# A change to a kernel

A Trainium2 kernel in raw Bass. Each change is traced through the code before it is run; then its result is given, and at the end why.

## The inputs

From the reference program:

~~~python
D_MODEL = 1024
BATCH = 1
SEQ = 512
DEPTH = 2
DEC_BATCH = 8
DEC_SEQ = 4
PAST_LEN = 256
PAGE_SIZE = 128
N_EVEN = (DEPTH + 1) // 2
N_ODD = DEPTH // 2
A_WIDTH = D_MODEL // 4
A_KERNEL = 3
DIL_GROUPS = ((128, 1), (512, 4), (2048, 16))
N_GROUPS_B = len(DIL_GROUPS)
HEADS_PER_GROUP = 4
HEAD_DIM = 64
B_QKV = N_GROUPS_B * HEADS_PER_GROUP * HEAD_DIM
B_OUT = HEADS_PER_GROUP * HEAD_DIM
IN_COLS = 3 * A_WIDTH + 3 * B_QKV
MIX_OUT = A_WIDTH + B_OUT
C_WIDTH = D_MODEL
C_KERNEL = 31
N_EXPERT_GROUPS = 4
EXPERTS_PER_GROUP = 8
N_EXPERTS = N_EXPERT_GROUPS * EXPERTS_PER_GROUP
TOP_K_IN_GROUP = 2
D_EXPERT = D_MODEL // 4
RMS_EPS = 1e-6
LN_EPS = 1e-5
NEG_INF = -1e30
kernel_name = "hybrid_shortconv_dilated_conformer_hmoe_step"
~~~

The reference program's inputs, by name, type and shape:

~~~text
x_prompt: float32 [1, 512, 1024]
x_sample: float32 [8, 4, 1024]
state_shortconv: float32 [1, 8, 2, 256]
cache_kv_w128: float32 [1, 8, 128, 2, 4, 64]
cache_kv_w512: float32 [1, 8, 256, 2, 4, 64]
cache_kv_w2048: float32 [1, 8, 256, 2, 4, 64]
state_conformer: float32 [1, 8, 30, 1024]
g_mix: float32 [2, 1024]
g_ffn: float32 [2, 1024]
g_final: float32 [1024]
w_in: float32 [1, 1024, 3072]
conv_a_w: float32 [1, 3, 256]
w_out: float32 [1, 512, 1024]
w_pw1: float32 [1, 1024, 2048]
b_pw1: float32 [1, 2048]
dw_w: float32 [1, 31, 1024]
dw_b: float32 [1, 1024]
ln_g: float32 [1, 1024]
ln_b: float32 [1, 1024]
w_pw2: float32 [1, 1024, 1024]
b_pw2: float32 [1, 1024]
w_router_group: float32 [2, 1024, 4]
b_router_group: float32 [2, 4]
w_router_expert: float32 [2, 1024, 32]
b_router_expert: float32 [2, 32]
w_gate: float32 [2, 32, 1024, 256]
w_up: float32 [2, 32, 1024, 256]
w_down: float32 [2, 32, 256, 1024]
~~~

## The kernel

This version passes the check below. Parts that the changes do not touch are left out, as marked.

~~~python
from contextlib import ExitStack
import concourse.bass as bass
import numpy as np
from concourse import mybir
F32 = mybir.dt.float32
BF16 = mybir.dt.bfloat16
I32 = mybir.dt.int32
ALU = mybir.AluOpType
ACT = mybir.ActivationFunctionType
AX = mybir.AxisListType
P = 128
D = 1024
KD = D // P
SEQ = 512
DEC_B, DEC_T = 8, 4
SAMPLES = DEC_B * DEC_T
TOK = SEQ + SAMPLES
# ... lines 18 to 44 left out
UP = SEQ + CK - 1
# ... lines 46 to 77 left out
A_ST = A_PT + 2 * 512
A_NB = A_YT + 4 * TOK
# ... lines 80 to 84 left out
PAIRS = [(kind, u, c) for c in range(2) for kind in range(2) for u in range(2)]
# ... lines 86 to 112 left out
def program(nc, x_in, w_mix0, kv_in, w_out, w_pw1, w_pw2, w_moe, smalls, consts, masks, rows, st_a, st_c,
            y_out, k_out, v_out, ua_p_out, ua_s_out, uc_p_out, uc_s_out):
    ctx = ExitStack()
    with ctx:
# ... lines 117 to 120 left out
        xn_dram = nc.dram_tensor("normed_rows", (TOK, D), F32, kind="Internal").ap()
        ys_dram = nc.dram_tensor("expert_outputs", (4 * TOK, 512), F32, kind="Internal").ap()
        spare_dram = nc.dram_tensor("spare_rows", (JOB, 32), F32, kind="Internal").ap()
        ring = sb("ring", [P, SLOTS, SLOT])
        X = sb("X", [P, TILES, D])
# ... lines 126 to 140 left out
        psum = ctx.enter_context(nc.psum_tensor("psum", [P, 8, 512], F32))
# ... lines 142 to 186 left out
        s_done = sem("s_done")
        max_ready = sem("max_ready")
        exp_done = sem("exp_done")
# ... lines 190 to 281 left out
        sc = [[view(A_SC + 1024 * b + 512 * hh, 512) for hh in range(2)] for b in range(2)]
        pT = [view(A_PT + 512 * b, 512) for b in range(2)]
        stt = view(A_ST, 64, "p (s k t h) -> p s k t h", s=2, k=2, t=4)
        moved = view(A_NB, 256)
        shares = view(A_NB + 256, 96)
# ... lines 287 to 347 left out
        def tiles_of(call):
            return list(enumerate(ODD_ORDER if call % 2 else range(TILES)))
# ... lines 350 to 402 left out
        def spans(n):
            kind, u, _ = PAIRS[n]
            ends = (P, 3 * P) if kind == 0 and u == 0 else (2 * P, 4 * P)
            return [(2 * u, 0, ends[0]), (2 * u + 1, ends[0], ends[1])]
        @block.sync
        def _(sp):
            def tokens_in(i):
                sp.dma_start(X[0:ROWS[i], i, :], x_in[P * i:P * i + ROWS[i], :]).then_inc(tile_in[i], 16)
# ... lines 411 to 519 left out
            sp.dma_start(uc_p_out, cu[:, :, SEQ:UP]).then_inc(outs_done, 16)
# ... lines 521 to 528 left out
        def _(pool):
# ... lines 530 to 542 left out
            for g in range(GROUPS):
                for r in range(2):
                    for hh in range(2):
                        for bb in range(2):
                            src = qkT[64 * hh:64 * hh + 64, 2 * g + r, SEQ:TOK].rearrange(
                                "p (q b i) -> p q b i", q=4, b=2)[:, :, bb, :]
                            c = 16 * bb + 4 * (2 * r + hh)
                            dst = qbd[64 * hh:64 * hh + 64, g, r, :, :].rearrange(
# ... lines 551 to 663 left out
            for c in range(KD):
# ... lines 665 to 667 left out
                rows_ = cs[:, c, :, :]
                windows = bass.AP(rows_.tensor, rows_.offset, [rows_.ap[0], [US, DEC_B], [1, DEC_T], [1, CK]])
# ... lines 670 to 682 left out
        def _(act):
            links = [0]
            def link(ins):
                links[0] += 1
                ins.then_inc(act_link, 1)
                act.wait_ge(act_link, links[0])
            def norm(call):
                act.wait_ge(stats_set, 1)
                nc.scalar.activation(stat[:, 1, 7:8], eps[:, 0:1], ACT.Sqrt)
                for s, i in tiles_of(call):
# ... lines 693 to 703 left out
                        t.then_inc(spread_kept, 1)
                    wait_residual(act, call, s, i)
                    link(nc.scalar.activation(xn[0:r, :], X[0:r, i, :], ACT.Square,
                                              accum_out=stat[0:r, 0, i:i + 1]))
                    nc.scalar.activation(stat[0:r, 1, i:i + 1], stat[0:r, 0, i:i + 1], ACT.Sqrt, scale=1.0 / D,
                                         bias=eps[0:r, 0:1]).then_inc(root_ready, 1)
                    if call < 4:
                        act.wait_ge(inv_ready, TILES * call + s + 1)
                        nc.scalar.activation(xn[0:r, :], X[0:r, i, :], ACT.Copy,
                                             scale=stat[0:r, 2, i:i + 1]).then_inc(xn_ready, 1)
                    if call % 2:
                        act.wait_ge(xn_ready, TILES * call + s + 1)
                        act.dma_start(xn_dram[P * i:P * i + r, :], xn[0:r, :]).then_inc(moe.xn_out[s % 2], 16)
            norm(0)
            def copy_pair(q):
                scale = SCALE if q < 2 else 1.0
                act.wait_ge(half_product, product(q, "p1"))
                nc.scalar.activation(of_pair(q, 0, 1), psum[:, mix_bank(q, "p1"), 0:HALF], ACT.Copy, scale=scale
                                     ).then_inc(mix_copied, 1)
                act.wait_ge(half_product, product(q, "p5"))
                nc.scalar.activation(of_pair(q, 1, 1), psum[:, mix_bank(q, "p5"), 0:HALF], ACT.Copy, scale=scale
                                     ).then_inc(mix_copied, 1)
            for m in range(23):
                b = proj_bank(m)
                if m == 20:
                    act.wait_ge(ss_max, 1)
                    nc.scalar.activation(ps, ps, ACT.Exp, bias=vec[:, 0:1], accum_out=vec[:, 1:2]).then_inc(ss_exp, 1)
                if 19 <= m <= 20:
                    continue
                if 2 <= m < 12:
                    if m % 2 == 0:
                        copy_pair(m // 2 - 1)
                    if m == 11:
                        act.wait_ge(proj_kept, 12)
                        act.dma_start(k_out, qkT[:, 6:12, :]).then_inc(outs_done, 16)
                    continue
                act.wait_ge(proj_done, m + 1)
                if m == 16:
                    for q in range(4):
                        t = nc.scalar.activation(vS[0:SAMPLES, 4, 192 * q:192 * q + 192],
                                                 psum[32 * q:32 * q + 32, b, 0:192], ACT.Copy)
                        if q < 3:
                            link(t)
                    t.then_inc(proj_kept, 1)
                    continue
                if 12 <= m < 16:
                    link(nc.scalar.activation(vS[:, m - 12, 0:256], psum[:, b, 0:256], ACT.Copy))
                    nc.scalar.activation(vS[:, m - 12, 256:768], psum[:, b + 1, :], ACT.Copy).then_inc(proj_kept, 1)
                    continue
                dst = qkT[:, m, :] if m < 12 else (aIn[:, m - 17, :] if m < 19 else gB[:, m - 21, :])
                nc.scalar.activation(dst.rearrange("p (h t) -> p h t", h=2), psum[:, b:b + 2, 0:HALF],
                                     ACT.Copy, scale=SCALE if m < 6 else 1.0).then_inc(proj_kept, 1)
                if m == 17:
                    act.wait_ge(proj_kept, 17)
                    act.dma_start(v_out[0:SEQ, 0:256].rearrange("(i p) c -> p i c", p=P), vS[:, 0:4, 0:256]
                                  ).then_inc(outs_done, 16)
                    act.dma_start(v_out[0:SEQ, 256:768].rearrange("(p r) c -> p r c", r=4), vS[:, 0:4, 256:768]
                                  ).then_inc(outs_done, 16)
                    act.dma_start(v_out[SEQ:TOK, :], vS[0:SAMPLES, 4, :]).then_inc(outs_done, 16)
            act.wait_ge(u_made, 6)
            act.dma_start(ua_p_out, uP[:, :, SEQ:SEQ + 2]).then_inc(outs_done, 16)
            act.dma_start(ua_s_out, uS[:, :, :, 4:6]).then_inc(outs_done, 16)
            for n, (kind, _, c) in enumerate(PAIRS):
                if n >= 2:
                    act.wait_ge(pt_done, 2 * n - 2)
                for hh in range(2):
                    h = 2 * c + hh
                    act.wait_ge(max_ready, 2 * n + hh + 1)
                    for t, lo, hi in spans(n):
                        nc.scalar.activation(sc[n % 2][hh][:, lo:hi], psum[:, hh, lo:hi], ACT.Exp,
                                             bias=stt[:, 0, kind, t, h:h + 1],
                                             accum_out=stt[:, 1, kind, t, h:h + 1]).then_inc(exp_done, 1)
                if n == 0:
                    act.wait_ge(samples_turned, 1)
                    nc.scalar.activation(view(A_PTC, 384), psum[:, 6, 0:384], ACT.Copy).then_inc(ss_kept, 1)
                    nc.scalar.activation(view(A_PTC + 384, P, parts=64), psum[0:64, 6, 384:512], ACT.Copy
                                         ).then_inc(ss_kept, 1)
                    nc.scalar.activation(view(A_PTN, 384, parts=32), psum[0:32, 7, 0:384], ACT.Copy
                                         ).then_inc(ss_kept, 1)
                if n == 3:
# ... lines 784 to 795 stand in the diff
                nc.scalar.activation(g4, g4, ACT.Exp).then_inc(moe.exps, 1)
                act.wait_ge(moe.shifts, 2 * n + 2)
                nc.scalar.activation(vec[:, 30:35], vec[:, 25:30], ACT.Exp).then_inc(moe.exps, 1)
                nc.scalar.activation(vec[:, 62:63], eps[:, 0:1], ACT.Silu)
                act.sem_inc(ex[n].kept, 1)
                act.wait_ge(moe.jobs, n + 1)
                def silu(it, u, first):
                    act.wait_ge(moe.gu_done, MSLOTS * it + (EXPERTS * n + u + 1))
                    if not first or u:
                        act.wait_ge(moe.act_ready, MSLOTS * it + (EXPERTS * n + u))
                    nc.scalar.activation(sg, psum[:, u % 2, 0:P], ACT.Silu).then_inc(moe.sg_ready, 1)
                def keep_y(it, u, first):
                    b = u % 3
                    act.wait_ge(moe.down_done, MSLOTS * it + (EXPERTS * n + u + 1))
                    if not first or u >= 3:
                        act.wait_ge(moe.y_out[b], 32 * it + 16 * (n * len(range(b, EXPERTS, 3)) + u // 3))
                    nc.scalar.activation(yj[b], psum[:, 4 + u % 2, :], ACT.Copy).then_inc(moe.y_kept, 1)
                def further(it, u):
                    def count(what):
                        return act.value_load(jt[0:1, bass.ds(MSLOTS * it + (EXPERTS * what + u), 1)],
                                                min_val=0, max_val=MORE)
                    chunks = count(0)
                    with act.If(chunks > 0):
                        before = count(1)
                        with act.Fori(0, chunks) as c:
                            act.wait_ge(ex[n].gu, before + c + 1)
                            nc.scalar.activation(more_act(n, 0), psum[:, 6, 0:P], ACT.Silu).then_inc(ex[n].sg, 1)
                            act.wait_ge(ex[n].out, 16 * (before + c) + 16)
                            act.sem_inc(moe.seen, 1)
                            act.wait_ge(ex[n].down, before + c + 1)
                            nc.scalar.activation(ye, psum[:, 6, :], ACT.Copy).then_inc(ex[n].kept, 1)
                def body(it, first, jobs):
                    for u in range(jobs):
                        if later(first, u):
                            further(it, u - 1)
                        silu(it, u, first)
                        if later(first, u):
                            keep_y(it, u - 1, first)
                over_experts(act, body)
                further(EXPERTS // MSLOTS, EXPERTS % MSLOTS - 1)
                keep_y(EXPERTS // MSLOTS, EXPERTS % MSLOTS - 1, False)
                if n == 1:
                    act.dma_start(gfin, rows[1:2, :].to_broadcast([P, D])).then_inc(row_in, 16)
                further_chunks, before_last = (act.value_load(jt[0:1, o:o + 1], min_val=0, max_val=MORE)
                                               for o in (EXPERTS - 1, 2 * EXPERTS - 1))
                for b in range(3):
                    act.wait_ge(moe.y_out[b], 16 * (n + 1) * len(range(b, EXPERTS, 3)))
                act.wait_ge(ex[n].out, 16 * (before_last + further_chunks) + 16)
                act.sem_inc(moe.all_out, 1)
            act.wait_ge(outs_done, 16 * 6)
            norm(1)
            experts(0)
            norm(2)
            def keep_sconv(c):
                act.wait_ge(sconv_summed, c + 1)
                out = cT[:, c, SEQ:TOK]
                nc.scalar.activation(out, out, ACT.Identity, bias=sv[:, V_DWB + c:V_DWB + c + 1]
                                     ).then_inc(sconv_kept, 1)
            def keep_parts(n):
                act.wait_ge(part_done, n + 1)
                if n:
                    act.wait_ge(pe_conv_done, n)
                nc.scalar.activation(parts, psum[:, 4:8, :], ACT.Copy).then_inc(part_kept, 1)
            def keep_pe_conv(n):
                c = PE_CONV[n]
                act.wait_ge(pe_conv_done, n + 1)
                nc.scalar.activation(cT[:, c, 0:SEQ], psum[:, 4, :], ACT.Identity,
                                     bias=sv[:, V_DWB + c:V_DWB + c + 1]).then_inc(pe_conv_kept, 1)
            def first_tap(c):
                act.wait_ge(u_ready, c + 1)
                nc.scalar.activation(cT[:, c, 0:SEQ], cu[:, c, 0:SEQ], ACT.Identity,
# ... lines 867 to 893 left out
            for h, (lo, hi) in enumerate(LN_PART):
# ... lines 895 to 907 left out
        def _(dve):
            links = [0]
            def link(ins):
                links[0] += 1
                ins.then_inc(dve_link, 1)
                dve.wait_ge(dve_link, links[0])
# ... lines 914 to 919 left out
            def norm(call, update):
                hT = hT_of(call)
                ahead = call == 2
                order = [i for _, i in tiles_of(call)]
# ... lines 924 to 948 left out
            def norm_and_route(call, done):
                n = call // 2
                logits, pick_group, pick_first, pick_second, places = routing(n)
                def update(s, h):
                    i = ODD_ORDER[s]
                    r = ROWS[i]
                    cols = slice(512 * h, 512 * h + 512)
                    if call == 3 and h == 0:
                        link(nc.vector.tensor_tensor(X[0:r, i, :], X[0:r, i, :], brow[0:r, :], ALU.add))
# ... lines 958 to 963 left out
                    nc.vector.tensor_tensor(X[0:r, i, cols], X[0:r, i, cols], src, ALU.add).then_inc(x_half, 1)
# ... lines 965 to 1052 left out
                dve.wait_ge(half_product, product(q, "p6"))
                add_product(of_pair(q, 0, 1), "p6", q, of_pair(q, 0, 1))
                dve.wait_ge(mix_summed, summed(f"u2_{q}"))
                add_product(of_pair(q, 1, 0), "p7", q, of_pair(q, 0, 1))
                dve.wait_ge(mix_copied, 2 * q + 2)
                dve.wait_ge(mix_summed, summed(f"u3_{q}"))
                t5 = of_pair(q, 1, 1)
                mix("u4", of_pair(q, 0, 1), of_pair(q, 0, 1), t5, ALU.add)
                mix("c22", t5, t5, of_pair(q, 1, 0), ALU.add)
                dve.wait_ge(mix_summed, summed(f"c22_{q}"))
                add_product(of_pair(q, 1, 0), "p4", q, of_pair(q, 1, 0))
                if q < 4:
                    sum_of("s2", q + 1)
                dve.wait_ge(half_product, product(q, "p3"))
                add_product(of_pair(q, 0, 1), "p3", q, of_pair(q, 0, 1))
                dve.wait_ge(mix_summed, summed(f"c12_{q}"))
                dve.sem_inc(proj_kept, 2)
                if q < 4:
                    sum_of("s4", q + 1)
            for c in range(2):
                b = proj_bank(19 + c)
                dve.wait_ge(proj_done, 20 + c)
                dve.wait_ge(proj_kept, 18 + c)
                if c == 0:
                    dve.wait_ge(state_a_in, 16)
                    dve.wait_ge(pool_link, 1)
                nc.vector.tensor_tensor(uP[:, c, 2:2 + HALF], psum[:, b, 0:HALF], aIn[:, c, 0:HALF],
                                        ALU.mult).then_inc(u_made, 1)
                nc.vector.tensor_tensor(uP[:, c, 2 + HALF:2 + SEQ], psum[:, b + 1, 0:SEQ - HALF],
                                        aIn[:, c, HALF:SEQ], ALU.mult).then_inc(u_made, 1)
                nc.vector.tensor_tensor(
                    uS[:, c, :, 2:6], psum[:, b + 1, SEQ - HALF:HALF].rearrange("p (b t) -> p b t", b=DEC_B),
                    aIn[:, c, SEQ:TOK].rearrange("p (b t) -> p b t", b=DEC_B), ALU.mult).then_inc(u_made, 1)
            dve.wait_ge(sample_products, 1)
            link(nc.vector.tensor_tensor(ps[:, 0:CACHED], psum[:, 6, 0:CACHED], cst[:, C_SM:C_SM + CACHED], ALU.add))
            link(nc.vector.tensor_tensor(ps[:, CACHED:544], psum[:, 7, 0:96], cst[:, C_SM + CACHED:C_SM + 544],
                                         ALU.add))
            nc.vector.tensor_reduce(vec[:, 0:1], ps, AX.X, ALU.max, negate=True).then_inc(ss_max, 1)
            dve.wait_ge(ss_exp, 1)
            link(nc.vector.reciprocal(vec[:, 2:3], vec[:, 1:2]))
            nc.vector.tensor_scalar(ps, ps, vec[:, 2:3], None, ALU.mult).then_inc(ss_norm, 1)
            nc.vector.tensor_reduce(fold, ident.rearrange("p (g c) -> p c g", g=4), AX.X, ALU.add
                                    ).then_inc(fold_made, 1)
            def short_tap(c, j):
                yp = yT[:, c, 0:SEQ]
                ys = yT[:, c, SEQ:TOK].rearrange("p (b t) -> p b t", b=DEC_B)
                w = sv[:, V_CA + 3 * c + j:V_CA + 3 * c + j + 1]
                for dst, src in ((yp, uP[:, c, j:j + SEQ]), (ys, uS[:, c, :, j:j + 4])):
                    if j == 0:
                        link(nc.vector.tensor_scalar(dst, src, w, None, ALU.mult))
                    else:
                        link(nc.vector.scalar_tensor_tensor(out=dst, in0=src, scalar=w, in1=dst,
                                                            op0=ALU.mult, op1=ALU.add))
            def short_gate(c):
                nc.vector.tensor_tensor(yT[:, c, :], yT[:, c, :], gB[:, c, :], ALU.mult).then_inc(ya_made, 1)
            def keep_samples():
                dve.wait_ge(samples_turned, 2)
                for r in range(2):
                    for hh in range(2):
                        for bb in range(2):
                            c = P * (2 * bb + r)
                            src = psum[64 * hh:64 * hh + 64, 7, c:c + P].rearrange("p (q c) -> p q c", q=4)
                            o = 16 * bb + 4 * (2 * r + hh)
                            dst = yT[64 * hh:64 * hh + 64, 2 + r, SEQ:TOK].rearrange(
                                "p (q b t) -> p q b t", q=4, b=2)[:, :, bb, :]
                            nc.vector.tensor_copy(dst, src[:, :, o:o + 4]).then_inc(so_kept, 1)
            def maxima(n, hh):
                kind, u, c = PAIRS[n]
                h = 2 * c + hh
                dve.wait_ge(s_done, 2 * n + hh + 1)
                if (kind, u) == (0, 0):
                    link(nc.vector.tensor_reduce(stt[:, 0, 0, 0, h:h + 1], psum[:, hh, 0:P], AX.X, ALU.max,
                                                 negate=True))
                    nc.vector.tensor_reduce(stt[:, 0, 0, 1, h:h + 1], psum[:, hh, P:3 * P], AX.X, ALU.max,
                                            negate=True).then_inc(max_ready, 1)
                else:
                    nc.vector.tensor_reduce(stt[:, 0, kind, 2 * u:2 * u + 2, h],
                                            psum[:, hh, :].rearrange("p (t k) -> p t k", t=2),
                                            AX.X, ALU.max, negate=True).then_inc(max_ready, 1)
            def keep_turned(n):
                w = spans(n)[1][2]
                for hh in range(2):
                    dve.wait_ge(pt_done, 2 * n + hh + 1)
                    if n:
                        dve.wait_ge(o_done, n)
                    nc.vector.tensor_copy(pT[hh][:, 0:w], psum[:, 2 + hh, 0:w]).then_inc(pt_kept, 1)
            dve.wait_ge(u_made, 6)
            for n in range(8):
                maxima(n, 0)
                maxima(n, 1)
                if n:
                    keep_turned(n - 1)
                if n == 4:
                    keep_samples()
                if n % 4 < 3:
                    short_tap(n // 4, n % 4)
                else:
                    dve.wait_ge(proj_kept, 21)
                    short_gate(n // 4)
            keep_turned(7)
            dve.wait_ge(exp_done, 32)
            dve.wait_ge(stats_moved, 1)
            picked = moved[:, 0:128].rearrange("p (a r h) -> p a r h", a=8, r=4)
            other = moved[:, 128:160].rearrange("p (i s h) -> p i s h", i=4, s=2)
            least = shares[:, 32:48].rearrange("p (t h) -> p t h", t=4)
            total = shares[:, 48:64].rearrange("p (t h) -> p t h", t=4)
            part = shares[:, 0:32].rearrange("p (k t h) -> p k t h", k=2, t=4)
            mass = shares[:, 64:96].rearrange("p (k t h) -> p k t h", k=2, t=4)
            link(nc.vector.tensor_tensor(picked, psum[:, 0, 0:128].rearrange("p (a r h) -> p a r h", a=8, r=4),
                                         bcast(cst[:, C_MOD:C_MOD + 4][:, None, :, None], [P, 8, 4, 4]), ALU.mult))
            link(nc.vector.tensor_reduce(moved[:, 128:160].rearrange("p (a h) -> p a h", a=8),
                                         picked.rearrange("p a r h -> p a h r"), AX.X, ALU.add))
            link(nc.vector.tensor_tensor(least, stt[:, 0, 0, :, :], other[:, :, 0, :], ALU.min))
            link(nc.vector.tensor_tensor(part[:, 0, :, :], least, stt[:, 0, 0, :, :], ALU.subtract))
            nc.vector.tensor_tensor(part[:, 1, :, :], least, other[:, :, 0, :], ALU.subtract).then_inc(max_ready, 1)
            dve.wait_ge(exp_done, 33)
            link(nc.vector.tensor_tensor(mass[:, 0, :, :], part[:, 0, :, :], stt[:, 1, 0, :, :], ALU.mult))
            link(nc.vector.tensor_tensor(mass[:, 1, :, :], part[:, 1, :, :], other[:, :, 1, :], ALU.mult))
            link(nc.vector.tensor_tensor(total, mass[:, 0, :, :], mass[:, 1, :, :], ALU.add))
            link(nc.vector.reciprocal(total, total))
            dve.wait_ge(qbd_made, 27)
            by_pair = share_rows.rearrange("p (t c k x) -> p c k t x", t=4, c=2, k=2)
            for c in range(2):
                mine = slice(2 * c, 2 * c + 2)
                nc.vector.tensor_tensor(by_pair[:, c, :, :, 0:2], part[:, :, :, mine],
                                        bcast(total[:, None, :, mine], [P, 2, 4, 2]), ALU.mult
                                        ).then_inc(share_ready, 1)
            dve.wait_ge(share_spread, 1)
            nc.vector.tensor_copy(share_cols, psum[:, 1, :]).then_inc(share_ready, 1)
            for c in range(2):
                y = yT[:, 2 + c, 0:SEQ]
                near, far = (view(A_SC + 1024 * c + 512 * k, 512) for k in range(2))
                dve.wait_ge(share_spread, c + 2)
                dve.wait_ge(o_copied, c + 1)
                dve.wait_ge(o_done, 8)
                link(nc.vector.tensor_tensor(y, psum[:, SHARE_BANK[2 * c], :], near, ALU.mult))
                link(nc.vector.tensor_tensor(
                    pT[c].rearrange("p (j r) -> p j r", r=4),
                    psum[:, SHARE_BANK[2 * c + 1], :].rearrange("p (j r) -> p j r", r=4),
                    far.rearrange("p (r j) -> p j r", r=4), ALU.mult))
                nc.vector.tensor_tensor(y, y, pT[c], ALU.add).then_inc(o_kept, 1)
            def combine(n):
                def update(i):
                    r = ROWS[i]
                    if i == 0:
# ... lines 1198 to 1200 left out
                    for k in range(2):
# ... lines 1202 to 1205 left out
                        nc.vector.scalar_tensor_tensor(out=X[0:r, i, :], in0=yg[i][0:r, D * k:D * k + D],
                                                       scalar=cw[0:r, ODD_ORDER.index(i), k:k + 1],
                                                       in1=X[0:r, i, :],
# ... lines 1209 to 1211 left out
            def routing(n):
# ... lines 1213 to 1241 left out
                def red(out, a, op):
                    link(nc.vector.tensor_reduce(out, a, AX.X, op))
# ... lines 1244 to 1282 left out
                def shares():
# ... lines 1284 to 1291 left out
                def places():
# ... lines 1293 to 1340 left out
                    shares()
                def tables(lo, hi):
# ... lines 1343 to 1347 left out
                    for e in range(2):
                        half = slice(64 * e, 64 * e + 64)
# ... lines 1350 to 1418 left out
            def glu(c):
# ... lines 1420 to 1429 left out
                link(nc.vector.scalar_tensor_tensor(out=cu[:, c, CK - 1 + HALF:UP], in0=psum[:, b + 1, 0:SEQ - HALF],
                                                    scalar=ba, in1=s[:, HALF:SEQ], op0=ALU.add, op1=ALU.mult))
                nc.vector.scalar_tensor_tensor(
                    out=cs[:, c, :, CK - 1:US], in1=s[:, SEQ:TOK].rearrange("p (b t) -> p b t", b=DEC_B),
                    in0=psum[:, b + 1, SEQ - HALF:HALF].rearrange("p (b t) -> p b t", b=DEC_B),
                    scalar=ba, op0=ALU.add, op1=ALU.mult).then_inc(u_ready, 1)
            def conv(c, lo, hi):
                out = cT[:, c, 0:SEQ]
# ... lines 1438 to 1440 left out
                for j in range(lo, hi):
                    w = sv[:, V_DW + CK * c + j:V_DW + CK * c + j + 1]
                    src = cu[:, c, j:j + SEQ]
# ... lines 1444 to 1449 left out
            def sample_sums(c):
                dve.wait_ge(sconv_made, c + 1)
                nc.vector.tensor_reduce(cT[:, c, SEQ:TOK].rearrange("p (b t) -> p b t", b=DEC_B), win[c % 2],
                                        AX.X, ALU.add).then_inc(sconv_summed, 1)
# ... lines 1454 to 1459 left out
            for h, (lo, hi) in enumerate(LN_PART):
# ... lines 1461 to 1465 left out
            for h, (lo, hi) in enumerate(LN_PART):
# ... lines 1467 to 1484 left out
            for i in range(TILES):
# ... lines 1486 to 1490 left out
                nc.vector.scalar_tensor_tensor(out=view(D * i, D, parts=r), in0=X[0:r, i, :],
# ... lines 1492 to 1494 left out
        def _(pe):
            mm, tr = nc.tensor.matmul, nc.tensor.transpose
            pe.wait_ge(ident_in, 16)
            def turn(call, s, halves=(0, 1)):
# ... lines 1499 to 1502 left out
                for h in halves:
# ... lines 1504 to 1508 left out
                    for k in range(4):
                        cols = slice(P * (4 * h + k), P * (4 * h + k) + P)
                        t = tr(psum[:, turn_bank(call, s, h), P * k:P * k + r],
                               X[0:r, i, cols] if call % 2 else xn_of(call, s, i)[0:r, cols], ident[0:r, 0:r])
                    t.then_inc(turned, 1)
            def stay_warm(times, bank=0):
                for _ in range(times):
# ... lines 1516 to 1537 left out
            def sample_scores():
# ... lines 1539 to 1550 left out
                for g in range(GROUPS):
                    for bb in range(2):
                        for r in range(2):
                            for q in range(4):
                                t = mm(psum[32 * q:32 * q + 32, 7, 32 * g:32 * g + 32], qbd[:, g, r, 2 * q + bb, :],
                                       qkT[:, 6 + 2 * g + r, SEQ:TOK], start=bb + r == 0, stop=bb + r == 2,
# ... lines 1557 to 1594 left out
            for m in range(23):
                b = proj_bank(m)
                if 2 <= m < 12:
                    if m in (2, 6):
                        pe.wait_ge(dense_w[m // 6], 16)
                    if m % 2 == 0:
                        pair_products(m // 2 - 1)
                    continue
                if m == 21:
                    sample_scores()
                chunk = 0 if m < 6 else 1 if m < 12 else 2 if m < 17 else 3
                if m in (2, 6, 12, 17):
                    pe.wait_ge(dense_w[chunk], 16)
                if m >= 3:
                    p = m - 3
                    if m == 12:
                        pe.wait_ge(mix_summed, summed("u3_4"))
                    else:
                        pe.wait_ge(proj_kept, 12 if m < 15 else min(p + 1, 19) if p < 21 else p - 1)
                    if p in (19, 20):
                        pe.wait_ge(u_made, 3 * (p - 18))
                w = ring[:, chunk, :].rearrange("p (k c) -> p k c", k=KD)
                if m == 16:
                    for k in range(KD):
                        for q in range(4):
                            t = mm(psum[32 * q:32 * q + 32, b, 0:192], hT[:, k, SEQ:TOK],
                                   w[:, k, 192 * q:192 * q + 192], start=k == 0, stop=k == KD - 1,
                                   tile_position=(0, 32 * q))
                elif 12 <= m < 16:
                    i = m - 12
                    for k in range(KD):
                        mm(psum[:, b, 0:256], hT[:, k, P * i:P * i + P], w[:, k, 0:256], start=k == 0, stop=k == KD - 1)
                    for k in range(KD):
                        t = mm(psum[:, b + 1, :], hT[:, k, i:SEQ:4], w[:, k, 256:768], start=k == 0, stop=k == KD - 1)
                else:
                    for h in range(1 if m < 2 else 0, 2):
                        t = proj_half(m, h)
                t.then_inc(proj_done, 11 if m == 12 else 1)
            def sample_turns():
                pe.wait_ge(ss_norm, 1)
                for t_, (rows_, _) in enumerate(VT):
                    tr(psum[0:rows_, 6, P * t_:P * t_ + P], ps[:, P * t_:P * t_ + rows_], ident)
                for g in range(GROUPS):
                    t = tr(psum[0:32, 7, P * g:P * g + P], ps[:, CACHED + 32 * g:CACHED + 32 * g + 32], ident)
                t.then_inc(samples_turned, 1)
            def sample_outs(bb):
                pe.wait_ge(ss_kept, 3)
                for s_, (rows_, g) in enumerate([(SAMPLES, g) for g in range(GROUPS)] + VT):
                    for q in range(4):
                        new = s_ < GROUPS
                        w = view((A_PTN if new else A_PTC) + P * (s_ if new else s_ - GROUPS) + 32 * q, 32, parts=rows_)
                        v = vS[0:SAMPLES, 4, 256 * g:256 * g + 256] if new else v_of(2 * q + bb)[0:rows_, s_ - GROUPS, :]
                        t = mm(psum[32 * q:32 * q + 32, 6, 256 * bb:256 * bb + 256], w, v, start=s_ == 0,
                               stop=s_ == GROUPS + 3, tile_position=(0, 32 * q))
                if bb:
                    t.then_inc(sample_products, 1)
            def sample_outs_turned():
                pe.wait_ge(so_sum, 1)
                for c in range(4):
                    t = tr(psum[:, 7, P * c:P * c + P], view(A_OS + P * c, P), ident)
                t.then_inc(samples_turned, 1)
            def scores(n):
                kind, _, c = PAIRS[n]
# ... lines 1658 to 1680 stand in the diff
                for hh in range(2):
                    pe.wait_ge(exp_done, 4 * n + 2 * hh + 2)
                    if n:
                        pe.wait_ge(pt_kept, 2 * n + hh - 1)
                    for b in range(spans(n)[1][2] // P):
                        t = tr(psum[:, 2 + hh, P * b:P * b + P], sc[n % 2][hh][:, P * b:P * b + P], ident)
                    t.then_inc(pt_done, 1)
            def weighted(n):
                kind, _, c = PAIRS[n]
                pe.wait_ge(pt_kept, 2 * n + 2)
                if n == 0:
                    pe.wait_ge(u_made, 6)
                if n == 4:
                    pe.wait_ge(so_kept, 8)
                for t_, lo, hi in spans(n):
                    for b, at in enumerate(range(lo, hi, P)):
                        tile_, g = (t_, 1 + b) if kind else (t_ + 1 - (hi - at) // P, 0)
                        for hh in range(2):
                            v = 256 * g + 64 * (2 * c + hh)
                            t = mm(psum[64 * hh:64 * hh + 64, 4 + 2 * c + kind, P * t_:P * t_ + P],
                                   vS[:, tile_, v:v + 64], pT[hh][:, at:at + P], start=b == 0, stop=at + P == hi)
                t.then_inc(o_done, 1)
            scores(0)
            for n in range(8):
                if n == 3:
                    sample_outs_turned()
                if n < 7:
                    scores(n + 1)
                if n == 0:
                    sample_turns()
                turned_scores(n)
                if n:
# ... lines 1713 to 1719 stand in the diff
            for i in range(4):
# ... lines 1721 to 1726 stand in the diff
                for k in range(blocks):
                    if call == 3:
                        pe.wait_ge(swish_done, k + 1)
                    for q in range(4):
                        t = mm(psum[32 * q:32 * q + 32, b, 0:256], src[:, k, SEQ:TOK],
                               weights(k, q // 2)[:, 256 * (q % 2):256 * (q % 2) + 256],
                               start=k == 0, stop=k == blocks - 1, tile_position=(0, 32 * q))
                t.then_inc(done, 1)
            pe.wait_ge(later_w[2], 32)
            pe.wait_ge(ya_made, 2)
            pe.wait_ge(so_kept, 8)
            project_samples(1, 2, yT, 4, out_weights, wo_done)
            pe.wait_ge(share_ready, 2)
            for t_ in range(4):
                t = tr(psum[:, 1, P * t_:P * t_ + P], share_rows[:, P * t_:P * t_ + P], ident)
            t.then_inc(share_spread, 1)
            pe.wait_ge(share_ready, 3)
            pe.wait_ge(qbd_made, 27)
            for g in range(4):
                if g == 3:
                    pe.wait_ge(spread_kept, 1)
                rows_ = slice(32 * g, 32 * g + 32)
                t = mm(psum[:, SHARE_BANK[g], :], spread_of[rows_, :], share_cols[rows_, :], start=True, stop=True,
                       tile_position=(32 * g, 0))
                if g % 2:
                    t.then_inc(share_spread, 1)
            def project(call, src, blocks, weights, done, after_first=None):
                n = call // 2
                for s, i in tiles_of(call):
                    r, b = ROWS[i], 2 * (s % 2)
                    if s >= 2:
                        pe.wait_ge(x_half, 10 * n + 2 * (s - 2) + 2)
                    if s == 0 and call == 3:
                        project_samples(call, b, src, blocks, weights, done)
                        after_first()
                    for h in range(2 if s else 0):
                        for k in range(blocks):
                            if call == 3 and s == 3 and h == 0:
                                pe.wait_ge(swish_done, KD + k + 1)
                            if h and k == blocks // 2:
                                router(call, s - 1)
                                if s == TILES - 1:
                                    turn(call, s, (0,))
                            t = mm(psum[0:r, b + h, :], src[:, k, P * i:P * i + r], weights(k, h),
                                   start=k == 0, stop=k == blocks - 1)
                        t.then_inc(done, 1)
                        if h == 0:
                            if s == 1 and call == 3:
                                pe.wait_ge(std_ready, 2)
                            turn(call, s - 1)
                turn(call, TILES - 1, (1,))
                router(call, TILES - 1)
            def router(call, s):
                n, i = call // 2, ODD_ORDER[s]
                r = ROWS[i]
                pe.wait_ge(rw_made, n + 1)
                for k in range(KD):
                    if k % 4 == 0:
                        pe.wait_ge(hT_ready, 10 * call + 2 * s + 1 + k // 4)
                    o = V_RW + 64 * (KD * n + k)
                    t = mm(psum[0:r, 4, 36 * s:36 * s + 36], turned_tile(s)[:, k, 0:r], sv[:, o:o + 36],
                           start=k == 0, stop=k == KD - 1)
                t.then_inc(moe.logits, 1)
# ... lines 1790 to 1794 left out
            def experts(n):
# ... lines 1796 to 1827 left out
                def turn_rows(it, v, first=False):
# ... lines 1829 to 1831 left out
                    rows_ = xg[v % 3].rearrange("t (d k) -> t k d", k=KD)
                    for k in range(KD):
                        o = P * (k % 4)
                        t = tr(psum[:, 3 + 4 * (k // 4), o:o + P], rows_[:, k, :], ident)
# ... lines 1836 to 1853 left out
                def turn_more_rows(chunk):
                    pe.wait_ge(ex[n].rows, 16 * chunk + 16)
                    pe.sem_inc(moe.seen, 1)
                    rows_ = xe.rearrange("t (d k) -> t k d", k=KD)
                    for k in range(KD):
                        t = tr(psum[:, 7, JOB * k:JOB * k + JOB], rows_[:, k, :], ident[0:JOB, 0:JOB])
# ... lines 1860 to 1950 left out
            def conv_parts(n):
# ... lines 1952 to 1956 left out
                for j in range(CK):
                    s = j % 4
                    for i in range(4):
                        t = mm(psum[32 * s:32 * s + 32, 4 + i, :], diags(n)[32 * i:32 * i + 32, j, :],
                               cu[32 * i:32 * i + 32, c, j:j + SEQ], start=j < 4, stop=j >= CK - 4,
# ... lines 1962 to 1970 left out
            def mean(k):
                wait_conv(pe, k)
                for h, (lo, hi) in enumerate(LN_PART):
# ... lines 1974 to 2051 left out
def kernel(**inputs):
# ... lines 2053 to 2057 left out
    arrays["x_in"] = cat([a["x_prompt"].reshape(SEQ, D), a["x_sample"].reshape(SAMPLES, D)])
# ... lines 2059 to 2064 left out
    for b in range(DEC_B):
        o = KV * (b % 3)
        for g, c in enumerate(caches):
# ... lines 2068 to 2072 left out
        v = [c[b, :, 1].reshape(KEYS[g], 256) for g, c in enumerate(caches)]
        for t, part in enumerate((v[0], v[1][0:P], v[1][P:], v[2])):
# ... lines 2075 to 2111 left out
    args = [nc.dram_tensor(n, v.shape, F32, kind="ExternalInput").ap() for n, v in arrays.items()]
    args += [nc.dram_tensor("out_" + n, s, F32, kind="ExternalOutput").ap() for n, s in outs.items()]
# ... lines 2114 to 2117 left out
    prompt, new = kv[0:SEQ], kv[SEQ:].reshape(DEC_B, DEC_T, 2, 3, 4, HD)
    p_kv = [con(prompt[SEQ - n:, :, g])[None, None] for g, n in enumerate((128, SEQ, SEQ))]
    s_kv = [con(new[:, :, :, g])[None] for g in range(3)]
    return (y[0:SEQ].reshape(1, SEQ, D), y[SEQ:].reshape(DEC_B, DEC_T, D),
# ... lines 2122 to 2125 left out
~~~

## The check

Each version is built for the chip and then run in the instruction-level simulator with its race detector on. The run must end, and the outputs must be finite and agree with the reference within bounds. A version can fail by a data race, a semaphore race, a deadlock, NaN or inf, wrong values, a read of memory that it has not written, or a refusal by the build. The simulator fills memory that was never written with NaN and refuses most reads of bytes that still belong to an earlier tile.

## Change 1, to the kernel above

~~~diff
--- before.py
+++ after.py
@@ -784,12 +784,13 @@
                     act.wait_ge(sample_products, 2)
                     nc.scalar.activation(view(A_OS, 512), psum[:, 6, :], ACT.Copy).then_inc(so_sum, 1)
             for c in range(2):
+                if c:
+                    act.wait_ge(max_ready, 17)
+                    nc.scalar.activation(shares[:, 0:32], shares[:, 0:32], ACT.Exp).then_inc(exp_done, 1)
                 act.wait_ge(o_done, 4 * c + 4)
                 act.wait_ge(pt_done, 2 * c + 14)
                 nc.scalar.activation(view(A_SC + 1024 * c, 1024, "p (k q) -> p k q", k=2),
                                      psum[:, 4 + 2 * c:6 + 2 * c, :], ACT.Copy).then_inc(o_copied, 1)
-            act.wait_ge(max_ready, 17)
-            nc.scalar.activation(shares[:, 0:32], shares[:, 0:32], ACT.Exp).then_inc(exp_done, 1)
             def experts(n):
                 act.wait_ge(moe.shifts, 2 * n + 1)
                 g4 = view(M_EXPS, 20)
@@ -1658,23 +1659,21 @@
                 if n == 0:
                     pe.wait_ge(masks_made, 2)
                     pe.wait_ge(proj_kept, 20)
-                else:
-                    pe.wait_ge(exp_done, 4 * n)
-                for t_, lo, hi in spans(n):
-                    o = (P if kind == 0 else 3 * P) + 2 * P - (hi - lo)
-                    for hh in range(2):
+                for hh in range(2):
+                    rows_ = slice(64 * hh, 64 * hh + 64)
+                    if n:
+                        pe.wait_ge(exp_done, 4 * n - 2 + 2 * hh)
+                    for t_, lo, hi in spans(n):
+                        o = (P if kind == 0 else 3 * P) + 2 * P - (hi - lo)
                         mm(psum[:, hh, lo:hi], mb[:, 0:P], mb[:, o:o + hi - lo], start=True, stop=False)
-                    for g in range(1 + kind):
-                        m = 2 * (g + kind) + c
-                        q = slice(t_, SEQ, 4) if kind else slice(P * t_, P * t_ + P)
-                        keys = slice(t_, SEQ, 4) if kind else slice(P * t_ + P - (hi - lo), P * t_ + P)
-                        for hh in range(2):
-                            rows_ = slice(64 * hh, 64 * hh + 64)
+                        for g in range(1 + kind):
+                            m = 2 * (g + kind) + c
+                            q = slice(t_, SEQ, 4) if kind else slice(P * t_, P * t_ + P)
+                            keys = slice(t_, SEQ, 4) if kind else slice(P * t_ + P - (hi - lo), P * t_ + P)
                             out = psum[:, hh, lo + P * g:lo + P * g + P] if kind else psum[:, hh, lo:hi]
                             t = mm(out, qkT[rows_, m, q], qkT[rows_, 6 + m, keys], start=False, stop=g == kind,
                                    tile_position=(64 * hh, 0))
-                            if g == kind and t_ % 2:
-                                t.then_inc(s_done, 1)
+                    t.then_inc(s_done, 1)
             def turned_scores(n):
                 if n == 0:
                     pe.wait_ge(proj_kept, 21)
@@ -1713,7 +1712,6 @@
                     weighted(n - 1)
                 if n in (1, 2):
                     sample_outs(n - 1)
-            weighted(7)
             last = stt.rearrange("p s k t h -> p s k (t h)")[:, :, 1, :]
             pe.wait_ge(exp_done, 32)
             pe.wait_ge(qbd_made, 25)
@@ -1721,6 +1719,7 @@
                 t = mm(psum[:, 0, 32 * i:32 * i + 32].rearrange("p (s x) -> p s x", s=2), perm[:, P * i:P * i + P], last,
                        start=True, stop=True)
             t.then_inc(stats_moved, 1)
+            weighted(7)
             def out_weights(k, h):
                 return ring[:, 3, D * k + 512 * h:D * k + 512 * h + 512]
             def project_samples(call, b, src, blocks, weights, done):
~~~

### Trace

1. Hunks in order.
- ACT tail: the `Exp` over `shares[:, 0:32]`, with its `max_ready` 17 wait and the 33rd `exp_done`, moves from after both O copies to between the c=0 copy (banks 4,5 to A_SC 0..1023) and the c=1 copy (banks 6,7 to A_SC 1024..2047).
- PE `scores(n)`: the hh loop goes outside the span loop. The wait `exp_done >= 4n` splits into `4n-2` and `4n`. `s_done` is raised after each hh. Banks 0 and 1.
- PE: `weighted(7)` is removed from before the stats matmuls.
- PE: `weighted(7)` is added after the `stats_moved` increment. Stats use bank 0, `weighted(7)` uses bank 7.

2. Scores, counts by hand. ACT raises `exp_done` twice per (n, hh).
- n=0: no `exp_done` wait. The `masks_made` and `proj_kept` waits still stand before both banks.
- n=1: hh=0 waits 2, reached after both spans of (0, hh0). hh=1 waits 4, reached after both spans of (0, hh1).
- n=4: waits 14 and 16; pair 3 ends hh0 at 14 and hh1 at 16.
- n=7: waits 26 and 28; pair 6 ends hh0 at 26 and hh1 at 28.

So bank hh is rewritten only after the exps that read it. The DVE maxima that read it come earlier still, because each exp waits for `max_ready, 2 * n + hh + 1`. For (kind,u)=(0,0) the first reduce is linked and the second raises the count.

3. `s_done`: does DVE see each bank complete? The old code raised it on the last g of the odd span, hh0 then hh1. The new `t` is the last product of span two for that hh. The increments are again 2n+1 then 2n+2, matching `dve.wait_ge(s_done, 2 * n + hh + 1)`. The Trainium skill's page on TensorE says matmuls start and complete in program order, so the mark covers the earlier span too.

4. Accumulation bits. For one bank with kind 1, n=2: mask 0:256 start, g=0 to 0:128, g=1 to 128:256, mask 256:512 start, then g=0 to 256:384 and g=1 to 384:512. The second start clears bits over the whole bank (the skill's PSUM page), but the first span receives no later accumulation. For kind 0, n=0: mask 0:128, product 0:128, mask 128:384, product 128:384. Per bank the sequence equals the old one; only the interleaving between banks changed. Names `rows_`, `o`, `m`, `q`, `keys` are all set before use.

5. New overlap: DVE `maxima(n+1, 0)` may now run while ACT does exp (n, hh1). Banks: DVE reads 0, ACT reads 1. PE may be filling bank 0 while DVE or ACT reads bank 1; these are different banks. In `stt`, offsets are 16·kind+4·t+h. n=0 hh1 uses 1 and 5 while n=1 hh0 writes 8 and 12. n=3 hh1 uses 25 and 29 while n=4 hh0 writes 2 and 6. The accumulators sit in the other half (s=1). Nothing is shared.

6. Cycle check for scores. `scores(n+1)` waits on exps of n, which need `maxima(n, ·)` and `pt_done` 2n-2. DVE reaches `maxima(n)` after `keep_turned(n-2)`, which needs `pt_done` 2n-2 and `o_done` n-2. PE has issued `turned_scores(n-2)` and `weighted(n-3)` before `scores(n)`, and issues that trip's work without needing n+1. The new thresholds never exceed the old ones, so no cycle arises.

7. Stats before `weighted(7)`. They wait `exp_done` 32, so every reader of bank 0 is finished and all of `stt` is written. `perm` is guarded by `qbd_made` 25; the printed Pool loop gives 3·2·2·2=24 copies, and the maker of the 25th is left out, with whatever it waits for. Would DVE block? It finishes `keep_turned(7)` on `pt_done` 16 and `o_done` 7. Both are issued before the stats, since trip n=7 runs `turned_scores(7)` then `weighted(6)`. `weighted(7)` then waits `pt_kept` 16, which that same `keep_turned(7)` supplies.

8. ACT tail, cycle question: c=0 copies on `o_done` 4 and `pt_done` 14. Then `max_ready` 17 needs 16 maxima plus the DVE `part[:, 1]` subtraction, which needs `exp_done` 32 and `stats_moved`. None of those waits on c=1. DVE's `exp_done` 33 then comes, and ACT proceeds to `o_done` 8, raised by `weighted(7)`. No loop. `exp_done` has ACT as its only incrementer shown, and PE never waits above 32.

9. c=0 copy: banks 4,5 are used by pairs 0..3, done at `o_done` 4. sc[0] is last transposed by pair 6, `pt_done` 14. PE meanwhile may write bank 7 or 0, and DVE reads bank 0. Disjoint. The c=1 copy still waits 8 and 16.

10. What lost its order? Formerly `exp_done` 33 implied `o_done` 8 and both copies complete; DVE inherited that.
- pT: DVE overwrites `pT[c]`, which `weighted(7)` reads. The printed `dve.wait_ge(o_done, 8)` stands before it.
- near/far: `o_copied, c + 1` covers each A_SC half.
- `share_rows`: DVE may now write it during `weighted(7)`. Its placement is left out. `weighted(7)` reads only vS and pT, and the Pool count `qbd_made` 27 precedes the DVE write. `moved` and `shares` lie at A_NB, beyond yT and above A_ST, outside pT.
- `share_cols`: written after `share_spread` 1, a PE instruction issued after `weighted(7)`.

11. PE banks after it. `project_samples(1, 2, ...)` writes bank 2: its last reader was `keep_turned(7)`, ordered by `pt_kept` 16. The transposes write bank 1, free since `exp_done` 32. `SHARE_BANK[g]` is left out. PE reaches it on `share_ready` 3, which no longer implies that the c=1 copy of banks 6 and 7 is finished. A value 6 or 7 at g=0..2 would be a race. Evidence printed: g=3 alone waits `spread_kept`, raised by ACT inside a `norm` after the copies; this fits g=3 reusing bank 2, and `share_ready` 3 frees bank 1, with 0 and 3 also idle. Bank 4 or 5 would be safe through the c=0 copy, which precedes the exp on ACT. So the visible pattern points away from 6 and 7, without proving it.

12. Values: `Exp` still reads `shares[:, 0:32]` after both subtractions (the first linked, the second raising `max_ready`), and DVE multiplies after 33. The operand is SBUF fp32, in place, as legal on ScalarE as in its old position.

13. Weighing. The counts, thresholds and accumulation order all close on printed lines. The riskiest new access is the DVE write into `pT[c]`, formerly sheltered by the late `Exp`; `dve.wait_ge(o_done, 8)` closes it. The remaining risk is a hidden `SHARE_BANK` value or a Pool wait behind `qbd_made` 25. The forecast is that the version passes; should it fail, a race on banks 6 or 7 is the likeliest form.

Verdict before the run: it passes the check (chance of passing: 83 in 100).

### Result

The version passed the check. It also gave the right result on a Trainium2 chip.

## Why change 1 passed

A near version failed with a data race:

~~~text
PsumBankConflict: PSUM bank conflict (core 0): DVE READ(psum) and the earlier PE WRITE(psum) both use PSUM bank 0, partitions 0-31, and nothing orders them: the earlier instruction is PE instruction #507 and engine DVE is only synchronized with PE instructions through #506.
Prior Instruction I-8707 :  PE Matmult out=[dt.float32@psum_set+128:[[4096, 128], [1, 256]]] in=[dt.bfloat16@mb_set+128:[[640, 128], [1, 256]], dt.bfloat16@mb_set:[[640, 128], [1, 128]]] start_tensor_calc=True stop_tensor_calc=False tile_size=(128, 128) tile_position=(0, 0) 
[cut]
~~~

From that version to this one (the hunks that bear on the fault; one other is left out):

~~~diff
--- before.py
+++ after.py
@@ -767,8 +767,8 @@
                 if n >= 2:
                     act.wait_ge(pt_done, 2 * n - 2)
-                for j, (t, lo, hi) in enumerate(spans(n)):
-                    act.wait_ge(max_ready, 2 * n + j + 1)
-                    for hh in range(2):
-                        h = 2 * c + hh
+                for hh in range(2):
+                    h = 2 * c + hh
+                    act.wait_ge(max_ready, 2 * n + hh + 1)
+                    for t, lo, hi in spans(n):
                         nc.scalar.activation(sc[n % 2][hh][:, lo:hi], psum[:, hh, lo:hi], ACT.Exp,
                                              bias=stt[:, 0, kind, t, h:h + 1],
@@ -1118,10 +1118,17 @@
                                 "p (q b t) -> p q b t", q=4, b=2)[:, :, bb, :]
                             nc.vector.tensor_copy(dst, src[:, :, o:o + 4]).then_inc(so_kept, 1)
-            def maxima(n, j):
-                kind, _, c = PAIRS[n]
-                t, lo, hi = spans(n)[j]
-                dve.wait_ge(s_done, 2 * n + j + 1)
-                nc.vector.tensor_reduce(stt[:, 0, kind, t, 2 * c:2 * c + 2], psum[:, 0:2, lo:hi], AX.X, ALU.max,
-                                        negate=True).then_inc(max_ready, 1)
+            def maxima(n, hh):
+                kind, u, c = PAIRS[n]
+                h = 2 * c + hh
+                dve.wait_ge(s_done, 2 * n + hh + 1)
+                if (kind, u) == (0, 0):
+                    link(nc.vector.tensor_reduce(stt[:, 0, 0, 0, h:h + 1], psum[:, hh, 0:P], AX.X, ALU.max,
+                                                 negate=True))
+                    nc.vector.tensor_reduce(stt[:, 0, 0, 1, h:h + 1], psum[:, hh, P:3 * P], AX.X, ALU.max,
+                                            negate=True).then_inc(max_ready, 1)
+                else:
+                    nc.vector.tensor_reduce(stt[:, 0, kind, 2 * u:2 * u + 2, h],
+                                            psum[:, hh, :].rearrange("p (t k) -> p t k", t=2),
+                                            AX.X, ALU.max, negate=True).then_inc(max_ready, 1)
             def keep_turned(n):
                 w = spans(n)[1][2]
@@ -1653,17 +1660,15 @@
                     pe.wait_ge(masks_made, 2)
                     pe.wait_ge(proj_kept, 20)
-                for j, (t_, lo, hi) in enumerate(spans(n)):
+                for hh in range(2):
+                    rows_ = slice(64 * hh, 64 * hh + 64)
                     if n:
-                        first_alone = j == 0 and hi <= spans(n - 1)[0][2]
-                        pe.wait_ge(exp_done, 4 * n - 2 if first_alone else 4 * n)
-                    o = (P if kind == 0 else 3 * P) + 2 * P - (hi - lo)
-                    for hh in range(2):
+                        pe.wait_ge(exp_done, 4 * n - 2 + 2 * hh)
+                    for t_, lo, hi in spans(n):
+                        o = (P if kind == 0 else 3 * P) + 2 * P - (hi - lo)
                         mm(psum[:, hh, lo:hi], mb[:, 0:P], mb[:, o:o + hi - lo], start=True, stop=False)
-                    for g in range(1 + kind):
-                        m = 2 * (g + kind) + c
-                        q = slice(t_, SEQ, 4) if kind else slice(P * t_, P * t_ + P)
-                        keys = slice(t_, SEQ, 4) if kind else slice(P * t_ + P - (hi - lo), P * t_ + P)
-                        for hh in range(2):
-                            rows_ = slice(64 * hh, 64 * hh + 64)
+                        for g in range(1 + kind):
+                            m = 2 * (g + kind) + c
+                            q = slice(t_, SEQ, 4) if kind else slice(P * t_, P * t_ + P)
+                            keys = slice(t_, SEQ, 4) if kind else slice(P * t_ + P - (hi - lo), P * t_ + P)
                             out = psum[:, hh, lo + P * g:lo + P * g + P] if kind else psum[:, hh, lo:hi]
                             t = mm(out, qkT[rows_, m, q], qkT[rows_, 6 + m, keys], start=False, stop=g == kind,
~~~

The fragile place is the handoff of score banks 0 and 1. PE now refills bank 0 while bank 1 is still being read, and signals each bank separately. It holds because the hand-over unit is the whole bank. `t.then_inc(s_done, 1)` comes after both spans of one `hh`, DVE's `maxima(n, hh)` reads only `psum[:, hh, ...]`, and `pe.wait_ge(exp_done, 4 * n - 2 + 2 * hh)` holds the refill until both exps of that bank have finished.

The near version handed over by span: `dve.wait_ge(s_done, 2 * n + j + 1)` released a read of `psum[:, 0:2, lo:hi]` once span `j` was done, while PE went on to the next span in the same banks. The message shows PE #507 writing 256 columns of bank 0 from column 128, with DVE synchronized only through #506. That fits the second-span mask product for kind 0, u 0, likely met by the first-span maximum. The columns are disjoint, but the PSUM page makes a collision depend on bank and quadrant, and the message applies the same bank rule.

In the tail, `dve.wait_ge(o_done, 8)` and `dve.wait_ge(o_copied, c + 1)`, both already in the code, keep for DVE's final products the order that the late `Exp` used to give as well.

The trace in hindsight. The forecast was right. Steps 2, 3 and 5 decided it: refill counts 4n-2 and 4n, `s_done` after both spans of a bank, and concurrent accesses on different banks. Recounted, the counts hold. Step 9's list of banks in use during the c=0 copy is too short: `turned_scores(7)` may write banks 2 and 3, `keep_turned` may read them, and `weighted(5)` may write bank 6; all are still disjoint from banks 4 and 5, so its conclusion stands. Step 13 ranked `pT[c]` as the riskiest access; it is closed by `o_done` 8, but the near version shows that the bank handoff was the easier one to break. Step 11 rested on the left-out `SHARE_BANK`, and step 7 on the unseen maker of the 25th `qbd_made`. The simulator pass settles both doubts for its race and deadlock rules, and the chip run gave the right result.

To carry over. When a change lets a reader start on part of a PSUM score tile earlier, check that each semaphore step hands over a whole bank (per quadrant), with every write to it finished and every read done before the refill; disjoint columns do not separate two engines.
